# A change to a kernel

A Trainium2 kernel in Tile. Each change is traced through the code before it is run; then its result is given, and at the end why.

## The inputs

From the reference program:

~~~python
D_MODEL = 1024
BATCH = 1
SEQ = 2048
DEPTH = 2
N_MIXERS = 2
N_A = (DEPTH + 1) // 2
N_B = DEPTH // 2
WIDTH = 3 * D_MODEL // 2
LRU_HEADS = 12
LRU_BLOCK = WIDTH // LRU_HEADS
CONV_A = 4
CONV_B = 3
LRU_C = 8.0
NORM_EPS = 1e-6
kernel_name = "hybrid_rglru_shortconv_trunk"
_drawn_inputs = setup_inputs
def setup_inputs(seed: int = 0) -> dict:
    key = jax.random.key(seed)
    ks = jax.random.split(key, 16)
    f32 = jnp.float32
    x = jax.random.normal(ks[0], (BATCH, SEQ, D_MODEL), f32)
    norm_g = 1.0 + 0.02 * jax.random.normal(ks[1], (DEPTH, D_MODEL), f32)
    a_w_in = jax.random.normal(ks[2], (N_A, D_MODEL, 2 * WIDTH), f32) * D_MODEL ** -0.5
    a_conv_w = jax.random.normal(ks[3], (N_A, CONV_A, WIDTH), f32) * CONV_A ** -0.5
    a_conv_b = 0.02 * jax.random.normal(ks[4], (N_A, WIDTH), f32)
    a_gate_w = jax.random.normal(ks[5], (N_A, LRU_HEADS, LRU_BLOCK, 2 * LRU_BLOCK), f32) * LRU_BLOCK ** -0.5
    a_gate_b = 0.02 * jax.random.normal(ks[6], (N_A, LRU_HEADS, 2 * LRU_BLOCK), f32)
    a0 = jax.random.uniform(ks[7], (N_A, WIDTH), f32, minval=0.9, maxval=0.999)
    a_lambda = jnp.log(a0) - jnp.log1p(-a0)
    a_w_out = jax.random.normal(ks[8], (N_A, WIDTH, D_MODEL), f32) * WIDTH ** -0.5
    b_w_in = jax.random.normal(ks[9], (N_B, D_MODEL, 4 * WIDTH), f32) * D_MODEL ** -0.5
    b_conv_w = jax.random.normal(ks[10], (N_B, CONV_B, WIDTH), f32) * CONV_B ** -0.5
    b_w_out = jax.random.normal(ks[11], (N_B, WIDTH, D_MODEL), f32) * WIDTH ** -0.5
    final_g = 1.0 + 0.02 * jax.random.normal(ks[12], (D_MODEL,), f32)
    return {"x": x, "norm_g": norm_g, "a_w_in": a_w_in, "a_conv_w": a_conv_w,
            "a_conv_b": a_conv_b, "a_gate_w": a_gate_w, "a_gate_b": a_gate_b,
            "a_lambda": a_lambda, "a_w_out": a_w_out, "b_w_in": b_w_in,
            "b_conv_w": b_conv_w, "b_w_out": b_w_out, "final_g": final_g}
def setup_inputs(seed=0):
    import zlib
    import numpy as np
    out = dict(_drawn_inputs(seed))
    spreads = {}
    factors = {'a_gate_b': 8.0, 'final_g': 2.887}
    for name, (base, spread) in spreads.items():
        noise = np.random.default_rng([zlib.crc32(name.encode()), seed]).standard_normal(out[name].shape)
        drawn = base * np.exp(spread * noise) if base else spread * noise
        out[name] = __import__('jax').numpy.asarray(drawn.astype(out[name].dtype))
    for name, factor in factors.items():
        out[name] = (out[name] * factor).astype(out[name].dtype)
    return out
~~~

## The kernel

This version passes the check below. Parts that the changes do not touch are left out, as marked.

~~~python
from contextlib import ExitStack
import concourse.bass as bass
import concourse.tile as tile
from concourse import mybir
from concourse._compat import with_exitstack
F32 = mybir.dt.float32
F16 = mybir.dt.float16
I32 = mybir.dt.int32
AF = mybir.ActivationFunctionType
ALU = mybir.AluOpType
AX = mybir.AxisListType
P = 128
D = 1024
# ... lines 14 to 16 left out
CH = 512
HALF = 1024
KB = D // P
# ... lines 20 to 35 left out
def trunk(ctx, tc, xT, xn, prm, wa, ga, oa, wb, ob, out):
# ... lines 37 to 39 left out
    opp = ctx.enter_context(tc.tile_pool(name="opp", bufs=1))
    wp = ctx.enter_context(tc.tile_pool(name="wp", bufs=1))
    wk = ctx.enter_context(tc.tile_pool(name="wk", bufs=1))
    ps = ctx.enter_context(tc.tile_pool(name="ps", bufs=1, space=bass.MemoryType.PSUM))
# ... lines 44 to 48 left out
        for half in range(2)
# ... lines 50 to 69 left out
    ROW = CH + 8
    def buf(pool, tag, name, bufs, dt=F32):
        return pool.tile([P, ROW], dt, tag=tag, name=name, bufs=bufs)[:, 0:CH]
# ... lines 73 to 77 left out
    def two_over(dst, src):
        v.tensor_scalar(
            out=dst.bitcast(I32), in0=src.bitcast(I32), scalar1=EXP_MASK, scalar2=None,
            op0=ALU.bitwise_xor,
        )
    def wrt(name):
        return buf(wp, "wr", name, 4)
# ... lines 85 to 91 left out
    def gains():
        t = [keep(4) for l in range(2)]
        for l in range(2):
            s.activation(
                keep(KB), col((PC_G0, PC_G1)[l], KB), AF.Square, accum_out=t[l][:, 0:1]
            )
            pt = ps.tile([P, 1], F32, tag="g", name="pt", bufs=2)
            nc.tensor.matmul(pt, ones, t[l][:, 0:1], start=True, stop=True)
            root(t[l][:, 1:2], pt)
            two_over(t[l][:, 2:3], t[l][:, 1:2])
            v.tensor_scalar(
                out=t[l][:, 3:4], in0=t[l][:, 1:2], scalar1=ROOT / H_TOP / W_TOP, scalar2=None,
                op0=ALU.mult,
            )
            gl = keep(KB)
            v.tensor_scalar(
                out=gl, in0=col((PC_G0, PC_G1)[l], KB), scalar1=t[l][:, 2:3],
                scalar2=0.5 * H_TOP / ROOT, op0=ALU.mult, op1=ALU.mult,
            )
            gs.append(gl)
            hs.append(t[l][:, 3:4])
    NSC = 4
    scs, nsc = [[keep(4) for i in range(2)] for n in range(NSC)], [0]
    zsqh = [keep(2 * NH) for half in range(2)]
    zsq = [zsqh[c // 2][:, c % 2 * NH : (c % 2 + 1) * NH] for c in range(4)]
    ab, e, z1, z2 = zsq
    splus, pos, neg = (keep(NH) for i in range(3))
    gbh = keep(2 * NH)
    stA = keep(NH)
    wsq, wsc = keep(2 * NH), [keep(2) for l in range(2)]
    zsc = [keep(3) for c in range(4)]
# ... lines 123 to 128 stand in the diff
    gates = [t[:, i * 2 * P : (i + 1) * 2 * P] for t in gts for i in range(2)]
    def constants():
        s.activation(ab, col(PC_LAM, NH), AF.Abs)
        s.activation(e, ab, AF.Exp, scale=-1.0)
        v.tensor_scalar(out=z1, in0=e, scalar1=2.0, scalar2=None, op0=ALU.add)
        v.reciprocal(z2, z1)
        v.tensor_tensor(out=z1, in0=e, in1=z2, op=ALU.mult)
        v.tensor_tensor(out=z2, in0=z1, in1=z1, op=ALU.mult)
        v.memset(splus, 1.0 / 19.0)
        for n in (17, 15, 13, 11, 9, 7, 5, 3, 1):
            v.tensor_tensor(out=splus, in0=splus, in1=z2, op=ALU.mult)
            v.tensor_scalar(out=splus, in0=splus, scalar1=1.0 / n, scalar2=None, op0=ALU.add)
        v.tensor_tensor(out=splus, in0=splus, in1=z1, op=ALU.mult)
        v.tensor_scalar(
            out=z1, in0=col(PC_LAM, NH), scalar1=-1.0, scalar2=0.0, op0=ALU.mult, op1=ALU.max
        )
        v.scalar_tensor_tensor(
            out=splus, in0=splus, scalar=2.0, in1=z1, op0=ALU.mult, op1=ALU.add
        )
        v.tensor_scalar(out=pos, in0=splus, scalar1=4.0, scalar2=None, op0=ALU.mult)
        v.tensor_scalar(out=neg, in0=splus, scalar1=-4.0, scalar2=None, op0=ALU.mult)
        v.tensor_scalar(
            out=gbh, in0=col(PC_GBR, 2 * NH), scalar1=0.5, scalar2=None, op0=ALU.mult
        )
        v.memset(stA, 0.0)
    NE, NSG, NOP = 9, 8, 58
    def et(name, dt=F32):
        return buf(wk, "e", name, NE, dt)
    def xct(name):
        return wk.tile([P, ROW], F32, tag="xc", name=name, bufs=10)[:, 0 : 3 + CH]
    def halos(t, half, n):
        for c in range(2):
            for m in range(2):
                if half + c == 0:
                    g.memset(t[m, 0, 0][:, 0:n], 0.0)
                else:
                    b = t[m, half, 0] if c else t[m, 0, 1]
                    g.tensor_copy(t[m, half, c][:, 0:n], b[:, CH : CH + n])
    def xt(name, dt=F32):
        return buf(opp, "x", name, 36, dt)
    def sgt(name):
        return buf(wk, "sg", name, NSG)
    def op32(name, dt=F32):
        return buf(opp, "op", name, NOP, dt)
    squared = [None]
    def add_square(acc, x, first, eng):
        if first:
            return s.activation(acc, x, AF.Square)
        sq = et("sq")[:, 0 : x.shape[1]]
        ins = s.activation(sq, x, AF.Square)
        squared[0] = eng.tensor_tensor(out=acc, in0=acc, in1=sq, op=ALU.add)
        return ins
    def sums_of(acc, ss, behind=None):
        for i in range(acc.shape[1] // P):
            ins = nc.tensor.matmul(
                ss[:, i : i + 1], acc[:, i * P : (i + 1) * P], ones[:, 0:1],
                start=True, stop=True,
            )
# ... lines 187 to 193 stand in the diff
        v.reciprocal(r, r)
        if queue:
            rd = dr.tile([CH], F32, tag="rd", name="rd", bufs=2)
            queue.dma_start(rd.rearrange("(i p) -> p i", p=P), r)
            queue.dma_start(inv, rd.partition_broadcast(P))
            return
        pn = ps.tile([P, CH], F32, tag="g", name="pn", bufs=2)[:, 0 : n * P]
# ... lines 201 to 207 stand in the diff
            if behind is not None:
                after(ins, behind)
        copy(inv, pn)
        return ins
    PR = 10000
    def inv_of(acc, inv, queue=None, copy=s.copy):
        ss = ps.tile([P, 4], F32, tag="g", name="ss", bufs=2)[:, 0 : acc.shape[1] // P]
        with tc.high_priority(PR):
            return sums_of(acc, ss), inv_from(ss, inv, queue, copy)
    def inv_between(acc, inv, queue=None):
        ss = ps.tile([P, 4], F32, tag="g", name="ss", bufs=2)[:, 0 : acc.shape[1] // P]
        with tc.high_priority(PR):
            sums_of(acc, ss, pe_last[0])
        if not queue:
            yield
        with tc.high_priority(PR):
            inv_from(ss, inv, queue, s.copy, pe_last[0])
        yield
    def normed(l, x, kk, inv):
        return v.scalar_tensor_tensor(
            out=x, in0=x, scalar=gs[l][:, kk : kk + 1], in1=inv, op0=ALU.mult, op1=ALU.mult
        )
    def add(ops, name, k, src):
        t = pair16(opp, "op", "op", NOP)
# ... lines 232 to 247 stand in the diff
                ins = normed(l, x[kk, c], kk, inv[c])
                if evac_last[0] is not None:
                    after(ins, evac_last[0])
        def block(name, k, kk, c):
            if (name, k) not in ops:
                norm(kk, c)
                add(ops, name, k, x[kk, c])
        t1, t2 = {}, {}
# ... lines 256 to 258 left out
        for k in ks:
# ... lines 260 to 262 left out
            add(ops, "T1", k, t1[k])
        yield
        for k in ks:
# ... lines 266 to 268 left out
            add(ops, "T2", k, t2[k])
# ... lines 270 to 284 left out
    def unit_squares(raw, order=range(4), behind=()):
        nsc[0] += 1
        sq, sw = scs[nsc[0] % NSC]
        for i, m in enumerate(order):
            junk = buf(wp, "ws", "junk", 2)
            ins = s.activation(junk, raw[m], AF.Square, accum_out=sq[:, m : m + 1])
            if behind:
                after(ins, behind[i])
        return sq, sw
    def unit_scale(l, sq, sw, behind=None):
        pt = ps.tile([P, 4], F32, tag="g", name="pt", bufs=2)
        ins = nc.tensor.matmul(pt, ones, sq, start=True, stop=True)
        if behind is not None:
            after(ins, behind)
        v.tensor_reduce(out=sw[:, 0:1], in_=pt, axis=AX.X, op=ALU.add)
        root(sw[:, 1:2], sw[:, 0:1])
        two_over(sw[:, 2:3], sw[:, 1:2])
        v.tensor_scalar(
            out=sw[:, 2:3], in0=sw[:, 2:3], scalar1=0.5 * W_TOP / ROOT, scalar2=None, op0=ALU.mult
        )
        v.tensor_scalar(
            out=sw[:, 3:4], in0=sw[:, 1:2], scalar1=hs[l], scalar2=ROOT,
            op0=ALU.mult, op1=ALU.mult,
        )
        return sw
    def load_weights(wdram, ordered=False, behind=None):
        raw = [wrt("wr") for n in range(4)]
        for n in range(4):
            ld = sp.dma_start(raw[n], wdram[:, n * CH : (n + 1) * CH])
            if ordered:
                in_order(ld)
# ... lines 316 to 342 stand in the diff
                sp.dma_start(raw[n], wdram[:, n * CH : (n + 1) * CH])
            for k in range(4):
                kk = slice(k * P, (k + 1) * P)
                for n in (kh, 2 + kh):
                    v.tensor_scalar(
                        out=gained[n][:, kk], in0=raw[n][:, kk],
                        scalar1=col(PC_G0 + 4 * kh + k), scalar2=None, op0=ALU.mult,
                    )
            yield
        sums = unit_squares(raw, (0, 2, 1, 3), w["squares"])
        yield
        sw = unit_scale(0, *sums, w["behind"])
        w["undo"] = sw[:, 3:4]
        yield
        for n in (0, 2, 1, 3):
            w[("A11", "A12", "A21", "A22")[n]] = split(raw[n], sw)
        yield
    def unit_weights(l, wdram, w, sw=None, behind=None, plain=False, ordered=True):
        raw = load_weights(wdram, ordered and sw is not None, behind)
        if sw is None:
            sums = unit_squares(raw)
            yield
            sw = unit_scale(l, *sums, pe_last[0])
        w["undo"] = sw[:, 3:4]
        w["scale"] = sw
        yield
        if plain:
            for name, n in (("A11", 0), ("A21", 2), ("A12", 1), ("A22", 3)):
                w[name] = split(raw[n], sw)
                yield
            return
        for name, a in combinations(raw):
            w[name] = split(a, sw)
            yield
    def combinations(raw):
        def wsum(x, y, op):
            t = buf(wp, "ws", "ws", 2)
            g.tensor_tensor(out=t, in0=x, in1=y, op=op)
            return t
        a11, a12, a21, a22 = raw
        yield "A11", a11
        s1 = wsum(a21, a22, ALU.add)
# ... lines 385 to 387 left out
        yield "A12", a12
        yield "S4", wsum(a12, s2, ALU.subtract)
        yield "S3", wsum(a11, a21, ALU.subtract)
        yield "A22", a22
    def mm3(acc, wh, wl, xh, xl, start, stop, behind=None):
        kw = dict(skip_group_check=True)
        ins = nc.tensor.matmul(acc, wh, xh, start=start, stop=False, **kw)
        if behind is not None:
# ... lines 396 to 401 stand in the diff
            after(ins, throttle[0])
    def acc_tile(name):
        return ps.tile([P, CH], F32, tag="acc", name=name, bufs=6)
    pending = []
    def flush():
        while pending:
            pending.pop(0)()
    def unit(w, ops, dest, done, end):
        undo = w["undo"]
        def product(acc, wn, xn, start, stop):
            for k in range(4):
                kk = slice(k * P, (k + 1) * P)
                t, x = w[wn], ops[xn, k]
                pe_last[0] = mm3(
                    acc, t[:, 0, kk], t[:, 1, kk], x[:, 0, :], x[:, 1, :],
                    start and k == 0, stop and k == 3,
                )
        def taken(m, c, acc):
            with tc.high_priority(1000):
                marked["ACT"] = s.activation(d[m, c], acc, AF.Copy, scale=undo)
        def plus(m, c, acc):
            with tc.high_priority(1000):
                ins = v.scalar_tensor_tensor(
                    out=d[m, c], in0=acc, scalar=undo, in1=d[m, c], op0=ALU.mult, op1=ALU.add
# ... lines 426 to 446 left out
        q = acc_tile("q")
        product(q, "A12", "B21", True, True)
# ... lines 449 to 456 left out
        def last():
            product(p, "A22", "T4", False, True)
# ... lines 459 to 461 left out
            end()
        pending.append(last)
    def unit_of_blocks(w, ops, dest, done, end, chunks=range(2), evict=None, pin=False):
        for c in chunks:
            accs = [acc_tile("acc") for m in range(2)]
            for kh in range(2):
                for k in range(4):
                    for m in range(2):
                        kk = slice(k * P, (k + 1) * P)
# ... lines 471 to 477 stand in the diff
                if kh == 0:
                    flush()
                    yield
            for m in range(2):
                if evict:
                    evict(m, c, accs[m], w["undo"])
                    continue
                d = dest(m, c)
                s.activation(d, accs[m], AF.Copy, scale=w["undo"])
# ... lines 487 to 512 stand in the diff
        deferred.append([steps, fn])
    def tick(n=1):
        for d in list(deferred):
            d[0] -= n
            if d[0] <= 0:
                deferred.remove(d)
                d[1]()
    extra = []
    def advance(side):
# ... lines 522 to 528 stand in the diff
    def in_proj(l, units, ops, first, side):
        none = iter(())
        SCALE = [0] * 4 + [1] + [0] * 4
        def take(n, half, w, prep, blocks, chunks=range(2), end=None, pace=None):
            _, dest, done, before, after, *evict = units[n]
            before(half)
            pace = list(pace or ())
            args = ()
            if blocks:
                take_out = evict and (lambda m, c, a, undo: evict[0](m, half, c, a, undo))
                args = chunks, take_out, n > 1
            for _ in (unit_of_blocks if blocks else unit)(
                w, ops[half], lambda m, c: dest(m, half, c), lambda m, c, t: done(m, half, c, t),
                lambda: end(half) if end else after(half), *args
            ):
                for _ in range(pace.pop(0) if pace else 1 + blocks):
                    next(prep, None)
                for _ in range(1 + blocks):
                    advance(side)
            if prep is not none and not pace:
                run(prep)
# ... lines 550 to 558 stand in the diff
            w = {}
            prep = iter(())
            if n < len(units):
                prep = unit_weights(
                    l, units[n][0], w, sw, behind=behind, plain=plain(n), ordered=False
                )
            next(prep, None)
            return w, prep
        blocks = l == 0
        w0, (w1, prep) = first
        def last_two(n, w):
            w1, prep = ahead(n + 1)
            take(n, 0, w, prep, False, pace=[0, 0, 0, 0, 1, 2, 2])
            take(n + 1, 0, w1, prep, False)
            w, prep = ahead(n, sw=w["scale"])
            take(n + 1, 1, w1, prep, False, pace=[2, 1, 1, 1, 1, 1, 1])
            take(n, 1, w, prep, False)
        if blocks:
            start_blocks(w0, w1)
            wn, prep = ahead(2, blocks_last[0])
            take(1, 1, w1, none, True)
            take(0, 1, w0, prep, True)
        else:
            take(0, 0, w0, prep, False)
            w0, prep = ahead(0)
            take(1, 0, w1, prep, False, pace=SCALE)
            take(1, 1, w1, prep, False)
            wn, prep = ahead(2)
            take(0, 1, w0, prep, False, pace=[0, 0, 1, 1, 2, 2])
        for n in range(2, len(units)):
# ... lines 589 to 592 left out
            wn, prep = ahead(n + 1)
# ... lines 594 to 596 left out
    def nothing(*_):
# ... lines 598 to 618 left out
    def z_square(z, kp, m, half, c, steps=SQUARED):
        def square():
            sq = zsq[2 * half + c]
# ... lines 622 to 626 left out
    def scale_from(sq, t, behind=None):
        pt = ps.tile([P, 2 * NH], F32, tag="g", name="pt", bufs=2)[:, 0 : sq.shape[1]]
        ins = nc.tensor.matmul(pt, ones, sq, start=True, stop=True)
# ... lines 630 to 641 left out
    def now(ins, eng=None):
# ... lines 643 to 645 left out
    def out_scale(wdram, t):
        sq = wsq
# ... lines 648 to 652 left out
        scale_from(sq, t, pe_last[0] or blocks_last[0])
# ... lines 654 to 656 left out
    def in_A(ops, first, head, side, before_end, beside):
        units, heads0 = [], []
# ... lines 659 to 661 left out
        def pair(hp):
            heads = (2 * hp, 2 * hp + 1)
            us, tails, sg, gw, taps, gu = {}, {}, {}, {}, [], []
            zs = {}, {}
            last = hp == NH // 2 - 1
            def conv(m, half, c, a, undo=None):
                h = heads[m]
                us[m, half, c] = u = buf(wk, "u", "u", 14)
                if undo is not None and not taps:
                    taps.append(tapt[hp % 2])
                    v.tensor_scalar(
                        out=taps[0], in0=col(PC_AW + 8 * hp, 8), scalar1=undo, scalar2=None,
                        op0=ALU.mult,
                    )
                def wc(k):
                    return col(PC_AW + 4 * h + k)
                def ac(k):
# ... lines 679 to 685 stand in the diff
                    for n in range(1, 4):
                        v.scalar_tensor_tensor(
                            out=u[:, n:], in0=a[:, 0 : CH - n], scalar=ac(3 - n), in1=u[:, n:],
                            op0=ALU.mult, op1=ALU.add,
                        )
                    v.tensor_scalar(
                        out=tail[:, 0:3], in0=a[:, CH - 3 : CH],
                        scalar1=1.0 if undo is None else undo, scalar2=None, op0=ALU.mult,
                    )
                    for n in range(1, 4) if before is not None else ():
                        v.scalar_tensor_tensor(
                            out=u[:, 0:n], in0=before[:, 3 - n : 3], scalar=wc(3 - n),
                            in1=u[:, 0:n], op0=ALU.mult, op1=ALU.add,
                        )
            gated, scanned = set(), set()
            def gate(m, half, c):
                if (m, half, c) in gated and (m, half, c) in scanned:
# ... lines 703 to 706 left out
                    z_done(
                        "A", hp, m, half, c, z, zs[half],
# ... lines 709 to 713 left out
            def mixer(half, c):
# ... lines 715 to 748 left out
                for m, (h, a, w, u) in enumerate(kept):
                    marked["POOL"] = g.tensor_tensor(out=u, in0=w, in1=u, op=ALU.mult)
                    v.tensor_tensor_scan(
                        out=u, data0=a, data1=u, initial=stA[:, h : h + 1],
                        op0=ALU.mult, op1=ALU.add,
                    )
                    v.tensor_copy(stA[:, h : h + 1], u[:, CH - 1 : CH])
                    scanned.add((m, half, c))
                    gate(m, half, c)
                yield
            def xdest(m, half, c):
                if not heads0:
                    heads0.extend(head())
                conv(m, half, c, heads0[m][:, 3 : 3 + CH])
            def xafter(half):
                side.extend([mixer(half, 0), mixer(half, 1)])
            def silu(m, half, c, a, undo):
                if not gu:
                    gu.append(gut[hp % 2])
                    v.tensor_scalar(
                        out=gu[0], in0=undo, scalar1=0.5, scalar2=None, op0=ALU.mult
                    )
                    gu.append(undo)
                sg[m, half, c] = t = buf(wk, "sz", "sg", 10)
                with tc.high_priority(1000):
                    s.activation(t, a, AF.Tanh, scale=gu[0])
                    v.scalar_tensor_tensor(
                        out=t, in0=t, scalar=1.0, in1=a, op0=ALU.add, op1=ALU.mult
# ... lines 777 to 784 stand in the diff
    def in_B(ops, first, side, before_end, beside):
        units = []
        def pair(jp):
            js = (2 * jp, 2 * jp + 1)
            cg, pb = {}, {}
            def cdest(m, half, c):
                cg[m, half, c] = sgt("cg")
                return cg[m, half, c]
            def pdest(m, half, c):
                pb[m, half, c] = xct("pb")
                return pb[m, half, c][:, 2 : 2 + CH]
# ... lines 796 to 799 left out
            def times(m, half, c):
                t = pb[m, half, c][:, 2 : 2 + CH]
# ... lines 802 to 856 left out
                z_done("B", jp, m, half, c, z, zs[half], tiles, steps)
# ... lines 858 to 872 left out
    def after(ins, first):
        tc.add_manual_dep(
            ins.ins, first.ins.name,
            mybir.DependencyInfo(mybir.DependencyClass.NoSync, mybir.DependencyReason.SCHED_ONLY),
            reason="order",
        )
# ... lines 879 to 882 left out
        if eng in last_of:
# ... lines 884 to 886 left out
    def out_scales(sq, t, wsc, behind=None):
# ... lines 888 to 909 left out
    NZS = 30
    class OutSums:
# ... lines 912 to 950 left out
        def split_w(self, pool, tag, bufs, a, eng=None):
# ... lines 952 to 958 left out
        def weights(self, pre):
            yield from pre
            for k in range(KH):
                raw = []
                for n in range(4):
                    raw.append(buf(wk, "wx", "wx", 4))
                    sp.dma_start(raw[n], self.raw_w(k, n))
                yield
                for name, a in self.sums_only(raw) if self.l == "A" else combinations(raw):
                    if name:
                        sp.dma_start(wt[self.l, name, k], self.split_w(wk, "wy", 2, a, "ACT"))
                    yield
# ... lines 971 to 996 left out
        def load_x(self, half, dest, q):
            m, c = dest
            t = self.x[half, m, c, q] = xt("xo")
            return sp.dma_start(t, xsrc(self.l, ND * m + q, 2 * half + c))
# ... lines 1001 to 1004 left out
        def split(self):
            _, make, *what = self.splits.pop(0)
            make(*what)
        def split_z(self, half, name, k):
            raw = self.raw.pop((half, name, k))
            pool, tag, bufs = (opp, "op", NOP) if self.l == "B" else (opp, "zs", NZS)
# ... lines 1011 to 1025 left out
        def run(self, emit, end_chunk, beside=nothing, ending=iter(())):
# ... lines 1027 to 1031 left out
            def product(acc, half, name, q, ts):
                start = SEVEN[name][2]
                for k in range(KH):
                    w, x = self.wops[name, k], self.zops[half, name, k]
                    kk = slice(q * P, (q + 1) * P)
                    behind = None if ts is CHUNK else last_of.get("PE")
                    mm = mm3(
# ... lines 1039 to 1044 left out
            def add_to_x(acc, half, name, q, ts, final):
                m, c = SEVEN[name][1]
                x = self.x[half, m, c, q]
                ins = v.scalar_tensor_tensor(
# ... lines 1049 to 1057 left out
            for half, order in enumerate(self.ORDERS):
                accs = {}
# ... lines 1060 to 1062 left out
                for p, (name, ts) in enumerate(steps):
# ... lines 1064 to 1069 left out
                    for q in range(ND):
                        self.fetch_to(n)
                        while self.splits and self.splits[0][0] <= n:
                            self.split()
                        if SEVEN[name][2]:
                            accs[chain, q] = acc_tile("acc")
                        a = accs[chain, q]
# ... lines 1077 to 1081 left out
                        beside(n)
                        tick(1 if ts is CHUNK else 0.5)
                        n += 1 if ts is CHUNK else 0.5
                    if ts is not CHUNK:
                        lag(0)
                lag(0)
    def xsrc(l, d, c):
        rows = slice(d * P, (d + 1) * P)
        if l == "A":
            return xT[rows, c * CH : (c + 1) * CH]
        return x2[c][rows, :]
    def load(l, k, c, t):
        ins = sp.dma_start(t, xsrc(l, k, c))
        if l == "B":
            in_order(ins)
        return t
    def run(gen):
        for _ in gen:
# ... lines 1100 to 1111 stand in the diff
        for i in range(4):
            t = wk.tile([P, D], F32, tag="xn", name="xn", bufs=4)
# ... lines 1114 to 1183 stand in the diff
        o = OutSums(l, wdram, t)
        def start(anchor):
            o.start(anchor)
            extra.append([0, 1, o.ahead()])
        return o, start
    def rest_of_extra():
# ... lines 1190 to 1196 stand in the diff
    rest_of_extra()
    hB, inv, sums, w0 = [{}, {}], {}, {}, {}
    early, sws = [], []
    xh, ended = [{}, {}], {}
    def emitA(c, d, x, ts, ins):
        sp.dma_start(x2[c][d * P : (d + 1) * P, :], x)
        xh[c // 2][d, c % 2] = x
        n = ended[c] = ended.get(c, 0) + 1
        if n == 1:
            sums[c] = et("sa")
            if c // 2 not in inv:
                inv[c // 2] = [xt("inv") for i in range(2)]
        add_square(sums[c], x, n == 1, v if (c, n) == (3, KB) else g)
        return n == KB
    def endA(c, ts):
        if c == 3:
            return
        steps = inv_between(sums[c], inv[c // 2][c % 2])
        for n in (3, 5) if c else (2, 4):
            defer(lambda: next(steps, None), n)
    def besideA(n):
        if n in (1, 5):
            raw = []
            u = n // 4
            for q in range(4):
                raw.append(buf(wk, "wx", "wx", 4))
                in_order(sp.dma_start(raw[q], wb[u][:, q * CH : (q + 1) * CH]))
            sws.append(unit_scale(1, *unit_squares(raw), pe_last[0]))
        if n >= 32 and n < 36:
            k = n - 32
            for kk, name in ((k, "B11"), (k + 4, "B21")):
                normed(1, xh[0][kk, 0], kk, inv[0][0])
                add(hB[0], name, k, xh[0][kk, 0])
        if n == 35:
            for ks in ((0, 1), (2, 3)):
                early.append(build_h(1, xh[0], inv[0], ks, hB[0], (0,)))
            early.append(unit_weights(1, wb[0], w0, sws[0]))
        if n >= 53:
            for kk in range(3 * n - 159, min(KB, 3 * n - 156)):
                normed(1, xh[1][kk, 0], kk, inv[1][0])
        while early and next(early[0], "end") == "end":
            early.pop(0)
    outA.run(emitA, endA, besideA)
    x = xh[1]
    while early:
        run(early.pop(0))
    w0 = w0, ahead(1, wb[1], sws[1])
    acc3 = sums[3]
    def second_half():
        h = build_h(1, x, inv[1], range(4), hB[1], (0,))
        steps = inv_between(acc3, inv[1][1])
        next(steps)
        next(h)
        for k in range(4):
            add(hB[1], "B21", k, x[k + 4, 0])
        yield
        next(steps)
        yield
        yield from h
# ... lines 1256 to 1262 stand in the diff
    def emitB(c, d, x, ts, ins):
        kept[c, d] = x
        f = x[:, ts]
        gain = col(PC_GF + d)
        if c not in sums:
            sums[c] = et("sa")
        n = count[c, ts.start, ts.stop] = count.get((c, ts.start, ts.stop), 0) + 1
        if ts is CHUNK:
            add_square(sums[c], f, n == 1, g)
            s.activation(f, f, AF.Copy, scale=gain)
            return n == KB
        turn("DVE", ins)
        acc = sums[c][:, ts]
        sq = acc if n == 1 else et("sq")[:, 0 : f.shape[1]]
        turn("ACT", s.activation(sq, f, AF.Square))
        if n == KB:
            squares[ts.start] = sq
        elif n > 1:
            turn("DVE", v.tensor_tensor(out=acc, in0=acc, in1=sq, op=ALU.add))
        if d in POOLED:
            turn("ACT", s.activation(f, f, AF.Copy, scale=gain))
        return n == KB
    def endB(c, ts):
        if ts is not CHUNK:
            defer(lambda: endings.append(last_chunk(c, ts)), 1 if ts is FIRST else 0)
            return
        iv = et("inv")
        def ended():
            yield from inv_between(sums[c], iv, g if c < 2 else None)
            for d in range(KB):
                f = kept[c, d]
                eng = g if d % 3 == 2 else v
# ... lines 1295 to 1300 left out
    def last_chunk(c, ts):
# ... lines 1302 to 1305 left out
        ss = ps.tile([P, 4], F32, tag="g", name="ss", bufs=2)[:, 0 : len(tiles)]
# ... lines 1307 to 1333 left out
        def times_inv(d):
# ... lines 1335 to 1338 left out
            else:
                ins = v.scalar_tensor_tensor(
# ... lines 1341 to 1361 left out
    outB.run(emitB, endB, ending=ending)
# ... lines 1363 to 1426 left out
~~~

## The check

Each version is built for the chip and then run in the instruction-level simulator with its race detector on. The run must end, and the outputs must be finite and agree with the reference within bounds. A version can fail by a data race, a semaphore race, a deadlock, NaN or inf, wrong values, a read of memory that it has not written, or a refusal by the build. The simulator fills memory that was never written with NaN and refuses most reads of bytes that still belong to an earlier tile. Tile gives a tile its slot at its first write; tiles of one tag take their slots in the order in which the code first writes them, while other ready work may be reordered; a deadlock over slots is found when the kernel is built.

## Change 1, to the kernel above

~~~diff
--- before.py
+++ after.py
@@ -123,6 +123,7 @@
     gts = [buf(cst, f"gts{m}", f"gts{m}", 1) for m in range(2)]
     zjunk = keep(CH)
     rows = [keep(4) for c in range(2)]
+    unscale = rows[0]
     tapt, gut = ([keep(n) for i in range(2)] for n in (8, 1))
     tailt = [[[keep(3) for c in range(4)] for m in range(2)] for i in range(2)]
     ws2 = keep(2 * CH).rearrange("p (m c) -> p m c", m=2)
@@ -187,7 +188,7 @@
             if behind is not None:
                 after(ins, behind)
         return ins
-    def inv_from(ss, inv, queue, copy, behind=None):
+    def inv_from(ss, inv, queue, copy, behind=None, eng=v):
         n = inv.shape[1] // P
         r = cst.tile([P, 4], F32, tag="r", name="r", bufs=2)[:, 0:n]
         s.activation(r, ss, AF.Sqrt, bias=epst[:, 0:1], scale=1.0 / D)
@@ -201,7 +202,7 @@
         dgs = buf(wk, "dg", "dg", 2)
         for i in range(n):
             dg = dgs[:, i * P : (i + 1) * P]
-            v.tensor_scalar(
+            eng.tensor_scalar(
                 out=dg, in0=col(PC_ID, P), scalar1=r[:, i : i + 1], scalar2=None, op0=ALU.mult
             )
             ins = nc.tensor.matmul(pn[:, i * P : (i + 1) * P], ones, dg, start=True, stop=True)
@@ -232,16 +233,14 @@
         hi = s.activation(t[:, 0, :], src, AF.Copy)
         ops[name, k] = t
         return hi, v.tensor_tensor(out=t[:, 1, :], in0=src, in1=t[:, 0, :], op=ALU.subtract)
-    def build_blocks(l, x, inv, ops):
-        ins = []
-        for c in range(2):
-            for kh in range(2):
-                for k in range(4):
-                    n = normed(l, x[k + 4 * kh, c], k + 4 * kh, inv[c])
-                    if len(ins) > 1:
-                        after(n, ins[-2][1])
-                    ins.append(add(ops, f"B{kh + 1}{c + 1}", k, x[k + 4 * kh, c]))
-                yield ins[-1]
+    built = []
+    def build_blocks(l, x, c, inv, ops):
+        for d in range(KB):
+            n = normed(l, x[d, c], d, inv)
+            if len(built) > 1:
+                after(n, built[-2][1])
+            built.append(add(ops, f"B{d // 4 + 1}{c + 1}", d % 4, x[d, c]))
+            yield built[-1]
     def build_h(l, x, inv, ks, ops, ready=()):
         def norm(kk, c):
             if c not in ready:
@@ -316,27 +315,15 @@
             if behind is not None:
                 after(ld, behind)
         return raw
-    last_hi = [None]
     def split(src, sw):
         t = pair16(wp, "wc", "wc", 8)
-        last_hi[0] = s.activation(t[:, 0, :], src, AF.Copy, scale=sw[:, 2:3])
+        s.activation(t[:, 0, :], src, AF.Copy, scale=sw[:, 2:3])
         v.scalar_tensor_tensor(
             out=t[:, 1, :], in0=src, scalar=sw[:, 2:3], in1=t[:, 0, :],
             op0=ALU.mult, op1=ALU.subtract,
         )
         return t
-    def block_weights(l, wdram, w):
-        raw = load_weights(wdram)
-        yield
-        sums = unit_squares(raw)
-        yield
-        sw = unit_scale(l, *sums, w["behind"])
-        w["undo"] = sw[:, 3:4]
-        for n in (0, 2, 1, 3):
-            w[("A11", "A12", "A21", "A22")[n]] = split(raw[n], sw)
-            yield
-    def first_weights(wdram, w):
-        raw, gained = ([sgt("w0") for n in range(4)] for i in range(2))
+    def first_weights(wdram, w, raw, gained):
         w["raw"] = gained
         for kh in range(2):
             for n in (kh, 2 + kh):
@@ -396,6 +383,7 @@
             after(ins, behind)
         nc.tensor.matmul(acc, wh, xl, start=False, stop=False, **kw)
         return nc.tensor.matmul(acc, wl, xh, start=False, stop=stop, **kw)
+    norm_last = [None]
     throttle, pe_last, blocks_last, evac_last = [None, None], [None], [None], [None]
     def hold(ins):
         if throttle[0] is not None:
@@ -471,7 +459,7 @@
                         t, x = w[f"A{m + 1}{kh + 1}"], ops[f"B{kh + 1}{c + 1}", k]
                         blocks_last[0] = mm3(
                             accs[m], t[:, 0, kk], t[:, 1, kk], x[:, 0, :], x[:, 1, :],
-                            kh + k == 0, kh + k == 4,
+                            kh + k == 0, kh + k == 4, None if k else norm_last[0],
                         )
                         if pin:
                             pe_last[0] = blocks_last[0]
@@ -487,26 +475,41 @@
                 done(m, c, d)
             yield
         end()
-    def first_blocks(w, x):
-        accs = w["accs"] = [acc_tile("acc") for m in range(2)]
+    def first_blocks(ws, x):
+        for w in ws:
+            w["accs"] = [acc_tile("acc") for m in range(2)]
         behind = None
-        for d in range(KB):
+        for u, d in [(u, d) for u in range(2) for d in range(2)] + [
+            (u, d) for d in range(2, KB) for u in range(2)
+        ]:
+            w = ws[u]
             kk = slice((d % 4) * P, (d % 4 + 1) * P)
             for m in range(2):
                 ins = nc.tensor.matmul(
-                    accs[m], w["raw"][2 * m + d // 4][:, kk], x[d, 0],
+                    w["accs"][m], w["raw"][2 * m + d // 4][:, kk], x[d, 0],
                     start=d == 0, stop=d == KB - 1, skip_group_check=True,
                 )
                 if behind is not None:
                     after(ins, behind)
             behind = yield ins
-    def first_done(accs, inv, behind):
-        t = [xct("xb") for m in range(2)]
+    def first_done(ws, inv, behind):
+        t = [xct("xb") for n in range(4)]
+        undo = ws[1]["undo"]
+        two_over(unscale[:, 0:1], undo)
+        v.tensor_scalar(
+            out=unscale[:, 0:1], in0=unscale[:, 0:1], scalar1=0.5, scalar2=None, op0=ALU.mult
+        )
         for m in range(2):
-            after(
-                v.tensor_tensor(out=t[m][:, 3 : 3 + CH], in0=accs[m], in1=inv, op=ALU.mult),
-                behind,
+            ins = v.tensor_tensor(
+                out=t[m][:, 3 : 3 + CH], in0=ws[0]["accs"][m], in1=inv, op=ALU.mult
             )
+            after(ins, behind)
+        for m in range(2):
+            ins = v.scalar_tensor_tensor(
+                out=t[2 + m][:, 3 : 3 + CH], in0=ws[1]["accs"][m], scalar=unscale[:, 0:1],
+                in1=inv, op0=ALU.mult, op1=ALU.mult,
+            )
+            after(ins, behind)
         return t
     deferred = []
     def defer(fn, steps):
@@ -522,7 +525,7 @@
         tick()
         for e in list(extra):
             e[0] += 1
-            if e[0] % e[1] == 0 and next(e[2], "end") == "end":
+            if e[0] > 0 and e[0] % e[1] == 0 and next(e[2], "end") == "end":
                 extra.remove(e)
         while side and next(side[0], "end") == "end":
             side.pop(0)
@@ -550,9 +553,10 @@
         def plain(n):
             return l == 0
         def start_blocks(w0, w1):
-            take(1, 0, w1, iter(()), True, end=nothing)
-            for m in range(2):
-                units[0][1](m, 0, 0)
+            take(1, 0, w1, iter(()), True, (1,), end=nothing)
+            for u in range(2):
+                for m in range(2):
+                    units[u][1](m, 0, 0)
             take(0, 0, w0, iter(()), True, (1,))
             units[1][4](0)
         def ahead(n, behind=None, sw=None):
@@ -679,7 +683,7 @@
                     return wc(k) if undo is None else taps[0][:, 4 * m + k : 4 * m + k + 1]
                 before = tails.get((m, 2 * half + c - 1))
                 tails[m, 2 * half + c] = tail = tailt[hp % 2][m][2 * half + c]
-                with tc.high_priority(1000 if undo is not None else 1):
+                with tc.high_priority(1 if (hp, half, c) < (0, 0, 2) else 1000):
                     ins = s.activation(u, a, AF.Identity, scale=ac(3), bias=col(PC_AB + h))
                     if undo is not None:
                         marked["ACT"] = ins
@@ -777,8 +781,10 @@
                     )
                 gated.add((m, half, c))
                 gate(m, half, c)
+            def gdest(m, half, c):
+                silu(m, half, c, heads0[2 + m][:, 3 : 3 + CH], first[1][0]["undo"])
             units.append((wa[2 * hp], xdest, nothing, beside, xafter, conv))
-            units.append((wa[2 * hp + 1], nothing, nothing, beside, nothing, silu))
+            units.append((wa[2 * hp + 1], gdest, nothing, beside, nothing, silu))
         for hp in range(NH // 2):
             pair(hp)
         in_proj(0, units, ops, first, side)
@@ -1100,12 +1106,13 @@
             pass
     w0, w1, hA = {}, {}, [{}, {}]
     inv0, inv1 = [[xt("inv") for c in range(2)] for half in range(2)]
-    prep0 = first_weights(wa[0], w0)
-    gains()
-    constants()
+    prep0 = first_weights(wa[0], w0, *([sgt("w0") for n in range(4)] for i in range(2)))
+    prep1 = first_weights(
+        wa[1], w1, [wrt("wr") for n in range(4)], [buf(wk, "mx", "w1", 10) for n in range(4)]
+    )
     x0, x1, xrows = {}, {}, {}
-    def load_x(x, c):
-        for d in range(KB):
+    def load_x(x, c, blocks=range(KB)):
+        for d in blocks:
             x[d, c % 2] = load("A", d, c, xt("xs"))
     def load_rows(c):
         xrows[c] = []
@@ -1114,70 +1121,82 @@
             xrows[c].append(t)
             r0 = c * CH + i * P
             sp.dma_start(t, xn[r0 : r0 + P, :])
-    for kh in range(2):
-        next(prep0)
-        for d in range(4 * kh, 4 * kh + 4):
-            x0[d, 0] = load("A", d, 0, xt("xs"))
-    prep = block_weights(0, wa[1], w1)
-    next(prep)
+    next(prep0)
+    gains()
+    load_x(x0, 0, (0, 1))
+    next(prep1)
+    load_x(x0, 0, (2, 3))
+    next(prep0)
+    next(prep1)
+    load_x(x0, 0, range(4, KB))
     load_rows(1)
     load_x(x0, 1)
     for c in (2, 3):
         load_rows(c)
         load_x(x1, c)
-    blocks0 = build_blocks(0, x0, inv0, hA[0])
     acc = et("sa")
     sq = [add_square(acc, x0[d, 0], d == 0, v) for d in range(KB)]
-    w0["squares"] = sq[1], sq[2], sq[3], sq[7]
+    w0["squares"] = sq[1], sq[1], sq[3], sq[3]
+    w1["squares"] = sq[1], sq[3], sq[7], sq[7]
     next(prep0)
-    next(prep)
-    firsts = first_blocks(w0, x0)
-    for d in range(5):
-        mm = next(firsts)
-    w0["behind"] = mm
-    ss = ps.tile([P, 4], F32, tag="g", name="ss", bufs=2)
-    with tc.high_priority(PR):
-        mm = sums_of(acc, ss, mm)
-    next(prep0)
-    mm = w1["behind"] = firsts.send(mm)
-    with tc.high_priority(PR):
-        mm = inv_from(ss, inv0[0], None, v.tensor_copy, mm)
-    run(prep)
-    firsts.send(mm)
-    blocks_last[0] = next(firsts)
-    split0 = [next(blocks0) for i in range(2)]
+    next(prep1)
     def sum_rows(c, behind):
         for i, t in enumerate(xrows[c]):
-            after(
-                s.activation(t, t, AF.Square, accum_out=rows[c % 2][:, i : i + 1]), behind
-            )
-    def inv_of_rows(c, inv):
+            ins = s.activation(t, t, AF.Square, accum_out=rows[c % 2][:, i : i + 1])
+            after(ins, behind[i])
+    def inv_of_rows(c, inv, behind):
         with tc.high_priority(PR):
-            inv_from(rows[c % 2], inv, None, v.tensor_copy, blocks_last[0])
-    sum_rows(1, split0[0][0])
+            return inv_from(rows[c % 2], inv, None, s.copy, behind, g)
+    firsts = first_blocks((w0, w1), x0)
+    mm = None
+    for step in range(2 * KB):
+        mm = firsts.send(mm)
+        if step == 5:
+            w0["behind"] = w1["behind"] = mm
+            ss = ps.tile([P, 4], F32, tag="g", name="ss", bufs=2)
+            with tc.high_priority(PR):
+                mm = sums_of(acc, ss, mm)
+            next(prep1)
+            next(prep0)
+            sum_rows(1, [sq[7]] * 4)
+        elif step == 7:
+            with tc.high_priority(PR):
+                mm = inv_from(ss, inv0[0], None, v.tensor_copy, mm)
+            run(prep1)
+            run(prep0)
+        elif step == 9:
+            mm = inv_of_rows(1, inv0[1], mm)
+        else:
+            mm = None
+    blocks_last[0] = norm_last[0] = mm
+    blocks0 = build_blocks(0, x0, 0, inv0[0], hA[0])
+    for _ in range(3):
+        next(blocks0)
+    constants()
+    chunk1 = list(build_blocks(0, x0, 1, inv0[1], hA[0]))
+    sum_rows(2, [hi for hi, _ in chunk1[0::2]])
     def head():
-        return first_done(w0["accs"], inv0[0], split0[-1][1])
+        return first_done((w0, w1), inv0[0], chunk1[-1][1])
     def second():
-        inv_of_rows(1, inv0[1])
-        split0.extend(blocks0)
-        run(prep0)
-        yield
-        h = build_blocks(0, x1, inv1, hA[1])
-        for c in range(2):
-            sum_rows(2 + c, split0[2 + c][0])
-            for _ in range(4 - 2 * c):
-                yield
-            inv_of_rows(2 + c, inv1[c])
+        h = [build_blocks(0, x1, c, inv1[c], hA[1]) for c in range(2)]
+        norm_last[0] = inv_of_rows(2, inv1[0], blocks_last[0])
+        yield
+        chunk2 = list(h[0])
+        sum_rows(3, [hi for hi, _ in chunk2[0::2]])
+        for _ in range(7):
             yield
-            for _ in range(2):
-                next(h)
-                yield
+        norm_last[0] = inv_of_rows(3, inv1[1], blocks_last[0])
+        yield
+        run(h[1])
+        yield
+        run(blocks0)
+        yield
     def ahead(l, wdram, sw=None):
         w = {}
         prep = unit_weights(l, wdram, w, sw)
         next(prep)
         return w, prep
-    first = w0, (w1, prep)
+    first = w0, (w1, iter(()))
     sideA = [second()]
     preA, preB = out_scale(oa, wsc[0]), out_scale(ob, wsc[1])
     def follows(l, wdram, t):
@@ -1190,7 +1209,7 @@
         while extra:
             run(extra.pop(0)[2])
     outA, startA = follows("A", oa, wsc[0])
-    extra.append([-50, 2, outA.weights(preA)])
+    extra.append([-30, 2, outA.weights(preA)])
     in_A(hA, first, head, sideA, startA, nothing)
     while sideA:
         advance(sideA)
@@ -1256,7 +1275,7 @@
     sideB = [second_half()]
     sums.clear()
     outB, startB = follows("B", ob, wsc[1])
-    extra.append([-24, 3, outB.weights(preB)])
+    extra.append([-48, 3, outB.weights(preB)])
     in_B(hB, w0, sideB, startB, nothing)
     rest_of_extra()
     kept, squares, endings, count = {}, {}, [], {}
~~~

### Trace

**Step 1. The diff in order.**
- `unscale = rows[0]`: a second name for a [P,4] constant tile.
- `inv_from` gains `eng`, which writes `dgs` (wk "dg", 2 slots).
- `build_blocks` takes one chunk and shares the list `built`.
- `last_hi` and `block_weights` go; `first_weights` is handed its tiles.
- `norm_last` orders the first block matmuls of each `kh`.
- `first_blocks` runs two units: four "acc" banks instead of two.
- `first_done` fills four "xc" tiles and writes `unscale`.
- `advance` fires an extra only when `e[0] > 0`.
- `start_blocks` skips chunk 0 of unit 1; `gdest` supplies it.
- The `conv` priority changes.
- The prologue is reordered: "mx" receives four `w1` tiles, "wr" four raw tiles, and `constants()` comes later.
- `second()` is rewritten; the extra offsets become -30 and -48.

**Step 2. Does `unscale` destroy the row sums of chunk 2?**
`sum_rows(2, ...)` writes `rows[0][:, i : i + 1]` for i = 0..3 before `in_A`. `two_over(unscale[:, 0:1], undo)` writes column 0 when `head()` runs, which is at `units[u][1](m, 0, 0)` for u = 0, m = 0. Before it comes `take(1, 0, w1, iter(()), True, (1,), end=nothing)`. That take has one chunk with two yields, and each yield makes `1 + blocks` = 2 calls of `advance`. The first call enters `second()`, whose `inv_of_rows(2, inv1[0], blocks_last[0])` reads all four columns with the Sqrt. The trace therefore holds write, Sqrt read, overwrite, and Tile makes the overwrite wait for the Sqrt. `sum_rows(3, ...)` uses `rows[1]`, and after the overwrite nothing else printed but the halving of `unscale` by 0.5 writes `rows[0]` before the two multiplies read `unscale`. The alias holds.

**Step 3. Is the value in `unscale` right?**
`silu` takes a PSUM value in units of true/undo: it uses `scale=gu[0]`, half of undo, and later undo. The new path holds raw x times gained weights, times inv, hence the true value, so it needs 1/undo. `two_over` flips the exponent E to 255-E, so 2^(E-127) becomes 2·2^-(E-127); the 0.5 makes that the inverse. This is the form `gains` and `unit_scale` use with their own 0.5. It requires undo to be a power of two. `root` and `ROOT` are in lines left out; undo is `sw[:, 1:2]` times `hs` times `ROOT`, a product of such roots and constants. Nothing printed contradicts it.

**Step 4. The loop over 16 steps.**
The pairs are (0,0),(0,1),(1,0),(1,1), then (0,2),(1,2) up to (0,7),(1,7): 4 + 12 = 16 sends, each finding a yield. `start=d == 0` and `stop=d == KB - 1` hold per unit and bank. At step 5 both `behind` values are set before `next(prep1)` and `next(prep0)` reach `unit_scale`. At step 7 `inv_from` returns a matmul, then both preps finish. At step 15 the else branch sets `mm = None`, so `blocks_last[0] = norm_last[0] = mm` stores None.

Does None break a user? `mm3` tests `if behind is not None`. `inv_of_rows(2, ...)` passes `blocks_last[0]` after eight `mm3` calls have set it, and `ahead(2, blocks_last[0])` comes later still. Only an ordering hint is lost.

**Step 5. PSUM slots.**
"acc" has 6: four for `first_blocks`, two for `take(1, 0, ..., (1,))`. The next two, in `take(0, 0, w0, ..., (1,))`, need two releases, from `silu` or from `first_done`, both written earlier. `first_done` waits on `chunk1[-1][1]`, a DVE instruction that needs `inv0[1]`, written at step 9 from matmuls that need no new acc bank.

"g" has 2: ss, then pt of w1, pt of w0, then pn. The Sqrt that frees ss is written after both pt tiles. It depends only on ss, while the first pt is freed by its `tensor_reduce`, so neither slot waits on itself.

**Step 6. SBUF slots and the SP queue.**
"wc" has 8: w1 takes four, then w0 four. `ahead(2)` splits only inside `take(0, 1, w0, prep, True)`, after the last use of w1.

"wr" raw tiles of w1 are freed by its splits at step 7. The "mx" `w1` tiles are freed by `first_blocks`. The other users of "mx" are in lines left out, and a space total cannot be formed.

"xn" has 4: `load_rows(2)` waits for `sum_rows(1)`, which needs only `xrows[1]` and `sq[7]`. `load_rows(3)` waits for `sum_rows(2)`, behind the hi parts of chunk 1; `x0` of chunk 1 was queued on SP before `load_rows(2)`. There is no circle.

**Step 7. Are blocks built before they are multiplied?**
`take(1, 0, ..., (1,))` and `take(0, 0, ..., (1,))` need B12 and B22 of half 0: all eight come from `chunk1`. They make 4 + 4 = 8 advances of `second()`. The second of them builds chunk 2, so `take(1, 1, w1, none, True)` finds B11 and B21 of half 1. Its first yield makes advances 9 and 10: `inv_of_rows(3)` and `run(h[1])`. Chunk 3 thus exists before its c = 1 matmuls. Advance 11 runs the last five of `blocks0`, before any n ≥ 2.

`norm_last` after advance 1 is a matmul that depends on `sum_rows(2)`, not on the kh = 1 matmuls ordered behind it. The same holds for chunk 3. In-place `normed` on chunk 0 follows `first_blocks` in the trace, so the raw reads come first.

**Step 8. `gdest` and the convolution.**
u = 0 runs first, so `heads0` holds four tiles before `heads0[2 + m]` is read. "xc" has 10. `first[1][0]` is `w1`, and its undo is set at step 5. `conv` of chunk 0 stores its tail before chunk 1 looks it up. `gate` accepts either order of `gated` and `scanned`.

**Step 9. Operand rules.**
`eng.tensor_scalar` on g reads `col(PC_ID, P)` and `r` and writes `dg`, all SBUF; the Trainium skill's PSUM page bars GpSimd only from PSUM. In `first_done` one input is PSUM and the other SBUF, within the one-PSUM-input rule of that page.

**Step 10. The delayed extras.**
Formerly -50 with period 2 fired at -48, since the remainder test passes for negatives. Now A's weights start 32 advances in. Is `wt` still written before it is read? `unit_of_blocks` gives 8 advances per unit half, about 184 over twelve units, leaving some 76 generator steps. Six k steps of about eight make 48, plus `preA`. `out_scale`'s yields and `startA`'s position are left out, so the margin is plausible but not closed. For B the offset also leaves most of the layer.

**Step 11. Weighing.**
No certain fault was met. The riskiest new access is the write of `unscale` over `rows[0]`, closed by `inv_of_rows(2, inv1[0], blocks_last[0])` running in the first `advance`. What remains open is the start of the weight generators, where a late finish could give a read of unwritten DRAM, and unseen space. The forecast is a pass.

Verdict before the run: it passes the check (chance of passing: 80 in 100).

### Result

The version passed the check.

## Why change 1 passed

A near version read memory that it had not written, or went out of bounds:

~~~text
RuntimeError: Attempt to read data for sbuf tensor fixed_310 (id: 6) accessed memory that's uninitialized
~~~

From that version to this one:

~~~diff
--- before.py
+++ after.py
@@ -1173,4 +1173,5 @@
     for _ in range(3):
         next(blocks0)
+    constants()
     chunk1 = list(build_blocks(0, x0, 1, inv0[1], hA[0]))
     sum_rows(2, [hi for hi, _ in chunk1[0::2]])
@@ -1183,5 +1184,5 @@
         chunk2 = list(h[0])
         sum_rows(3, [hi for hi, _ in chunk2[0::2]])
-        for _ in range(8):
+        for _ in range(7):
             yield
         norm_last[0] = inv_of_rows(3, inv1[1], blocks_last[0])
~~~

The place that could most easily have broken is the moved `constants()`. The change deletes it after `gains()` in the prologue and puts it back after the first three blocks of `blocks0`.

It is the only printed writer of `splus`, `pos`, `neg` and `gbh`, and the only printed one that gives `stA` its first value. One reader outside the call is printed: the scan in `mixer`, with `initial=stA[:, h : h + 1]`. The mixer updates `stA` itself through `v.tensor_copy(stA[:, h : h + 1], u[:, CH - 1 : CH])`, but only after its first read, so the zero must come from `v.memset(stA, 0.0)`.

The new call stands before `in_A(...)`. Mixers enter `side` only through `xafter` inside `in_A`, so every write in `constants()` is traced before those reads and Tile orders each read behind it. The call's place among the normed blocks affects timing only.

The near version lacks this one call and yields eight times, not seven, before `inv_of_rows(3, inv1[1], blocks_last[0])`; its run stopped with "accessed memory that's uninitialized" on `fixed_310`. The message names the tile, `fixed_310`, but not the instruction. The extra yield only moves the norm of chunk 3 one advance later, still ahead of its c = 1 matmuls, and leaves nothing unwritten, so the unwritten part of that tile is one that `constants()` fills; which one is not shown.

The deciding rule comes from the checker's statement and the message: a version can fail by a read of memory that it has not written.

On a chip. No chip run of this version is shown, and a pass in the simulator leaves that open.

The trace in hindsight. The forecast was right. The deciding check was missing: step 1 lists "`constants()` comes later", and no later step asks who writes `stA`, `neg` or `gbh` before the mixers read them. Step 11 instead ranks `unscale` over `rows[0]` as riskiest, which the near run does not test.

The recounts agree: 16 sends, 8 advances before `take(1, 1, w1, none, True)`, five remaining blocks, and (184 - 32) / 2 = 76.

Step 10's "Six k steps of about eight", the power of two in step 3 and the "mx" sharing in step 6 rest on left-out lines. The pass settles for the simulator that the weight generators finish in time, that space suffices and that `unscale` is accurate enough.

To carry over. When a change moves a setup call that fills several constant tiles, list every tile it writes and check that the call still stands, once, before the code that traces the first read of each.
